# A change to a kernel

A Trainium2 kernel in Tile. Each change is traced through the code before it is run; then its result is given, and at the end why.

## The inputs

From the reference program:

~~~python
D_MODEL = 1024
BATCH = 1
SEQ = 1024
DEPTH = 1
RWKV_HEADS = 8
RWKV_HD = 64
RWKV_W = RWKV_HEADS * RWKV_HD
DECAY_LORA = 64
ICLR_LORA = 64
VRES_LORA = 32
GATE_LORA = 128
LNX_EPS = 64e-5
SB_HEADS = 8
SB_HD = 64
SB_W = SB_HEADS * SB_HD
SB_BLOCK = 128
MEM_LEN = 256
MEM_HEADS = 4
MEM_HD = 128
MEM_W = MEM_HEADS * MEM_HD
N_BRANCH = 3
BRANCH_W = 512
D_FF = 2816
CONV_W = 3
NORM_EPS = 1e-6
RWKV_SPLITS = (RWKV_W, RWKV_W, RWKV_W, DECAY_LORA, ICLR_LORA, GATE_LORA)
RWKV_COLS = sum(RWKV_SPLITS)
IN_COLS = RWKV_COLS + 3 * SB_W + MEM_W + N_BRANCH * D_MODEL
kernel_name = "hybrid_rwkv7_stickbreak_memxattn_convffn"
~~~

The reference program's inputs, by name, type and shape:

~~~text
x: float32 [1, 1024, 1024]
mem: float32 [1, 256, 1024]
norm1_g: float32 [1, 1024]
w_in: float32 [1, 1024, 6912]
shift_mu: float32 [1, 1792]
decay_w0: float32 [1, 512]
decay_w2: float32 [1, 64, 512]
iclr_a0: float32 [1, 512]
iclr_a2: float32 [1, 64, 512]
gate_g2: float32 [1, 128, 512]
k_k: float32 [1, 512]
k_a: float32 [1, 512]
r_k: float32 [1, 8, 64]
lnx_g: float32 [1, 512]
lnx_b: float32 [1, 512]
vres_v0: float32 [0, 512]
vres_v1: float32 [0, 512, 32]
vres_v2: float32 [0, 32, 512]
sb_q_norm_g: float32 [1, 64]
sb_k_norm_g: float32 [1, 64]
mem_norm_g: float32 [1, 1024]
w_mem_kv: float32 [1, 1024, 1024]
mem_q_norm_g: float32 [1, 128]
mem_k_norm_g: float32 [1, 128]
w_branch: float32 [1, 3, 512, 1024]
w_out: float32 [1, 1024, 1024]
norm2_g: float32 [1, 1024]
w_up: float32 [1, 1024, 5632]
conv_w: float32 [1, 3, 5632]
conv_b: float32 [1, 5632]
w_down: float32 [1, 2816, 1024]
~~~

## The kernel

This version passes the check below. Parts that the changes do not touch are left out, as marked.

~~~python
import functools
import itertools
import math
from contextlib import ExitStack
import numpy as np
import concourse.bass as bass
import concourse.tile as tile
from concourse import mybir
from concourse._compat import with_exitstack
F32 = mybir.dt.float32
F32R = mybir.dt.float32r
BF16 = mybir.dt.bfloat16
# ... lines 13 to 15 left out
T = 1024
# ... lines 17 to 19 left out
NG = NC // 2
# ... lines 21 to 26 left out
PCOLS = {}
# ... lines 28 to 38 left out
for _name, _w in (("ident", 128), ("blk", 128), ("ones", 128), ("mm", 128), ("ind", 2)):
# ... lines 40 to 42 left out
class Trunk:
    def __init__(self, ctx, tc, I, out):
        self.ctx, self.tc, self.nc, self.I, self.out = ctx, tc, tc.nc, I, out
# ... lines 46 to 49 left out
    def nm(self, s):
        self.uid += 1
        return f"{s}_{self.uid}"
    def t4(self, tag="w4", dt=F32, n=1024):
        pool = self.pool_a if tag in ("A", "it") else self.pool_w
        return pool.tile([128, n], dt, name=self.nm(tag), tag=tag, bufs=self.bufs_w[tag])
    def ps(self, tag="g"):
        return self.pool_ps.tile([128, 512], F32, name=self.nm(tag), tag=tag, bufs=self.bufs_p[tag])
    def small(self, tag, shape, dt=F32, bufs=2):
        return self.pool_s.tile(shape, dt, name=self.nm(tag), tag=tag, bufs=bufs)
    def par(self, name, i=0, n=1):
        o, _ = PCOLS[name]
        return self.params[:, o + i : o + i + n]
    def load_w(self, src, after=None):
# ... lines 64 to 87 left out
    def mm3(self, outs, w, x, first, last):
        for pi, (a, b) in enumerate(((0, 0), (0, 1), (1, 0))):
            for h, o in enumerate(outs):
                self.mmul(o, w[a], x[b][h], start=(first and pi == 0), stop=(last and pi == 2))
    def proj(self, src):
        w = self.split_w(src)
        out = [self.ps("mm"), self.ps("mm")]
# ... lines 95 to 98 left out
    def transpose(self, out, in_):
        n = in_.shape[0]
        self.pinned(self.nc.tensor.transpose(out, in_, self.ident[:n, :n]))
    def pinned(self, ins):
        if self.pin:
            self.tc.keep_in_program_order(ins)
            if self.strict:
                self.behind(ins, self.last_fixed.get(ins.ins.engine))
            self.last_fixed[ins.ins.engine] = ins
        return ins
# ... lines 109 to 113 left out
    def mmul(self, *a, **k):
        self.pinned(self.nc.tensor.matmul(*a, **k))
    def colsum(self, out, sq, ones, start=True, stop=True):
        for q in (0, 64):
            self.mmul(out[q : q + 64], sq[:, q : q + 64], ones, start=start, stop=stop)
    def setup(self):
        nc, tc = self.nc, self.tc
        E = self.ctx.enter_context
        self.pool_c = E(tc.tile_pool(name="const", bufs=1))
        self.bufs_p = {"mm": 4, "g": 4}
        self.pool_ps = E(tc.tile_pool(name="psum", bufs=4, space=bass.MemoryType.PSUM))
        self.pool_d = E(tc.tile_pool(name="dram", bufs=1, space=bass.MemoryType.DRAM))
        self.pool_wt = E(tc.tile_pool(name="weights", bufs=2))
# ... lines 127 to 133 left out
        self.ident, self.blk, self.ones = kon("ident"), kon("blk"), kon("ones")
        self.mm_mask, self.ind = kon("mm"), kon("ind")
# ... lines 136 to 138 left out
        self.td = self.pool_d.tile([2, NG, 2, 64, 2, 128], F32, name="td")
        self.yd = self.pool_d.tile([3, 4, 128, 1024], F32, name="yd")
# ... lines 141 to 147 left out
    def consts(self):
        nc = self.nc
        self.half = self.pool_c.tile([128, 16], F32, name="half")
        nc.vector.memset(self.half, -0.5)
# ... lines 152 to 158 left out
    def rsqrt(self, out, ss, n, scale, eps, fixed=False):
# ... lines 160 to 164 left out
        nc.gpsimd.tensor_tensor(out, t[:, :n], self.half[:, :n], ALU.pow)
    def startup(self):
# ... lines 167 to 171 left out
        pi = self.ps("g")
        for _ in range(13):
            self.mmul(pi, idle[:, :128], idle[:, :512], start=True, stop=True)
# ... lines 175 to 179 left out
        def load_x():
            k = len(xr)
            xr.append(load(nc.sync, self.t4("at"), self.I["xT"][k * 128 : (k + 1) * 128, :]))
# ... lines 183 to 250 left out
        pps = [[self.ps(t), self.ps(t)] for t in ("mm", "mm", "g")]
        opened = set()
        def product(k, i, parts=((0, 0), (0, 1), (1, 0))):
            ks = slice(k * 128, (k + 1) * 128)
            for a, b in parts:
                for h, o in enumerate(pps[i]):
                    self.mmul(o, ws[i][a][:, ks], self.xin(k)[b][h], start=i not in opened, stop=(k == 7 and (a, b) == (1, 0)))
# ... lines 258 to 274 left out
        return self.shifted(4, "at", pps[2])
    def row_norm(self, sq):
        nc = self.nc
        pst = self.ps("g")
# ... lines 279 to 288 left out
        self.rex = self.t4("at")
        for j in range(8):
            nc.scalar.activation(self.rex[:, j * 128 : (j + 1) * 128], self.ones, AF.Copy, scale=self.rsc[:, j : j + 1])
    def row_spread(self):
        for h, pt in enumerate(self.bcast_heads(self.rex)):
            self.nc.scalar.activation(self.rbc[:, h * 512 : (h + 1) * 512], pt, AF.Copy)
# ... lines 295 to 309 left out
    def finish_tails(self):
        while self.tails:
            self.tails.pop(0)()
# ... lines 313 to 322 left out
    def bcast_heads(self, ex):
        out = []
        for h in range(2):
            pt = self.ps("g")
            for j in range(4):
                self.transpose(pt[:, j * 128 : (j + 1) * 128], ex[:, (h * 4 + j) * 128 : (h * 4 + j + 1) * 128])
            out.append(pt)
        return out
    def head_ss(self, sq):
        nc = self.nc
        pst = self.ps("g")
# ... lines 334 to 343 left out
    def shift_item(self, ti, out, name):
        w = self.split_w(self.I["w_in"][ti])
        yield
        pp = [self.ps("mm"), self.ps("mm")]
# ... lines 348 to 355 left out
        out.append(self.shifted(ti, "at", pp))
# ... lines 357 to 361 left out
    def rwkv_prep(self, p, krv, need):
# ... lines 363 to 369 left out
        if p == 0:
            for _ in range(6):
# ... lines 372 to 375 left out
        for hs in halves:
            pa, pu = self.ps("g"), self.ps("g")
            self.mmul(pa, lora[64:128, cs], wa[64:128, hs], start=True, stop=True)
            self.mmul(pu, lora[0:64, cs], wa[0:64, hs], start=True, stop=True)
            act(a[:, hs], pa, AF.Sigmoid, bias=self.par("a0", p))
            act(su[:, hs], pu, AF.Sigmoid, bias=self.par("w0", p))
# ... lines 382 to 384 left out
        act(kp, a, AF.Identity, scale=self.par("k_a", p), bias=self.omka[:, p : p + 1])
        yield
        yield
        cc = Q = su
        self.pinned(nc.vector.tensor_tensor_scan(cc, self.seg, su, 0.0, ALU.mult, ALU.add))
# ... lines 390 to 396 left out
        nc.gpsimd.tensor_tensor(inv, mx, self.half[:, :16], ALU.pow)
        g = self.t4("qk")
        for hs in halves:
            pgh = self.ps("g")
            self.mmul(pgh, lora[:, 512 + p * 128 : 512 + (p + 1) * 128], self.sg[:, hs], start=True, stop=True)
            act(g[:, hs], pgh, AF.Copy)
        act(P, cc, AF.Exp, scale=-EXPM, bias=self.offs[:, 0:1])
        pc = self.pc[p]
        act(pc, cc.rearrange("p (c s) -> p c s", c=NC)[:, :, 63], AF.Exp, scale=-EXPM)
        act(Q, cc, AF.Exp, scale=EXPM, bias=self.offs[:, 1:2])
        for _ in range(3):
# ... lines 408 to 413 left out
        for h, hs in enumerate(halves):
            pt = self.ps("g")
            for j in range(4):
                self.transpose(pt[:, j * 128 : (j + 1) * 128], v[:, (h * 4 + j) * 128 : (h * 4 + j + 1) * 128])
            act(vt[:, hs], pt, AF.Copy)
# ... lines 419 to 430 left out
        for hs in halves:
            pbs.append(self.ps("g"))
            self.mmul(pbs[-1], self.blk, rk[:, hs], start=True, stop=True)
        for hs, bc in zip(halves, bcs):
# ... lines 435 to 437 left out
        def chain(h, out):
            hs = halves[h]
            bk, ra = self.t4("qk"), self.t4("qk")
            out.extend((bk, ra))
            bk4, ra4 = (x.rearrange("p (c u s) -> p c u s", c=8, u=2) for x in (bk, ra))
# ... lines 443 to 445 left out
            self.spill(p, h, 0, ra, nc.sync)
# ... lines 447 to 452 left out
        def gram(h, bk, ra):
            pms = []
            for f in range(2):
                pm = [self.ps("g"), self.ps("g")]
                for c in range(4):
                    o = (f * 4 + c) * 128
                    for h2 in range(2):
                        q = slice(h2 * 64, h2 * 64 + 64)
                        self.mmul(pm[h2][:, c * 128 : (c + 1) * 128], bk[q, o : o + 128], ra[q, o : o + 128], start=True, stop=True)
                pms.append(pm)
            for f, pm in enumerate(pms):
                mt = self.t4("at")
# ... lines 465 to 471 left out
                for h2 in range(2):
                    i0 = p * 32 + h2 * 16 + h * 8 + f * 4
                    nc.sync.dma_start(self.mad[i0 : i0 + 4].rearrange("c s t -> s c t"), mt4[64 - h2 * 64 : 128 - h2 * 64, :, h2, 64:128])
# ... lines 475 to 482 left out
        def turned(h, bp):
            bt = self.t4("at")
            for f in range(2):
                pt = self.ps("g")
                for c in range(4):
                    self.transpose(pt[:, c * 128 : (c + 1) * 128], bp[:, (f * 4 + c) * 128 : (f * 4 + c + 1) * 128])
                act(bt[:, f * 512 : (f + 1) * 512], pt, AF.Copy)
            self.spill(p, h, 256, bt, nc.scalar)
# ... lines 491 to 493 left out
        bp = decayed(0, u0[0])
        for hs, pb in zip(halves, pbs):
            tt(bon[:, hs], pb, v[:, hs], ALU.mult)
        yield
        stt(bon, bon, self.par("lnx_b", p), g, ALU.add, ALU.mult)
        act(g, g, AF.Copy, scale=self.par("lnx_g", p))
        nc.sync.dma_start(self.ggd[p, 1], bon)
        nc.scalar.dma_start(self.ggd[p, 0], g)
        yield
        yield from gram(0, *u0)
        rest = chain(1, u1)
        next(rest)
        yield
        turned(0, bp)
        next(rest)
        yield
        next(rest)
        yield
        bp = decayed(1, u1[0])
        yield
        yield
        yield from gram(1, *u1)
        yield
        turned(1, bp)
        nc.gpsimd.dma_start(self.inst[p * 32 : p * 32 + 32], self.mad[p * 32 : p * 32 + 32])
        yield
    def inverse(self):
        nc = self.nc
        X = self.inst
        for s in range(1, 63):
            n = 63 - s
            tmp = self.t4("it")
            tv = tmp[:, : s * n].rearrange("p (j t) -> p j t", j=s)
            self.pinned(nc.vector.tensor_tensor(tv, X[:, 0:s, s : s + 1].to_broadcast([128, s, n]), X[:, s : s + 1, s + 1 : 64].to_broadcast([128, s, n]), ALU.mult))
            yield
            self.pinned(nc.vector.tensor_tensor(X[:, 0:s, s + 1 : 64], X[:, 0:s, s + 1 : 64], tv, ALU.add))
            yield
        nc.vector.memset(X.rearrange("p s t -> p (s t)")[:, 0 : 64 * 64 : 65], 1.0)
        for p in range(4):
# ... lines 533 to 539 stand in the diff
        nc = self.nc
        self.y = [self.t4("qk") for _ in range(4)]
        uv, v1 = self.t4("ys", n=512), self.t4("v1", n=256)
        U = [uv[:, :256], uv[:, 256:]]
        nc.gpsimd.memset(U[0], 0.0)
        hq = [slice(0, 64), slice(64, 128)]
        heads = [(p, h2) for p in range(4) for h2 in range(2)]
        Ls, VTs, Vs = {}, {}, {}
        norm = iter(())
        def load(g, p, what="LV"):
            if "L" in what:
                last = (g * 4 + p) % 8 == 7
                Ls[g, p] = self.t4("it", n=1080)[:, :1024] if last else self.t4("at")
                nc.sync.dma_start(Ls[g, p], self.scr[p, g])
            if "V" in what and p % 2 == 0:
                V2 = Vs[g, p // 2] = self.t4("qk")
                for h2 in range(2):
                    nc.sync.dma_start(V2[hq[h2], h2 * 256 : h2 * 256 + 256], self.vd[p // 2, h2, g].rearrange("s c i -> s (c i)"))
                nc.sync.dma_start(V2[:, 512:768], self.td[p // 2, g].rearrange("h s p i -> (h s) (p i)"))
                for i in range(2):
                    VTs[g, p + i] = [V2[:, h2 * 256 + i * 128 : h2 * 256 + i * 128 + 128] for h2 in range(2)], V2[:, 512 + i * 128 : 640 + i * 128]
        for p in range(4):
            load(0, p, "L")
        yield
        for p in range(0, 4, 2):
            load(0, p, "V")
        yield
        for p in range(4):
            load(1, p)
        yield
        bA, bW, bY, bS = (self.ps("g") for _ in range(4))
        col = [slice(p * 64, p * 64 + 64) for p in range(4)]
        two = lambda x: x.rearrange("p (i c) -> p i c", i=2)
        def chunk(c):
            g, cc = c // 2, c % 2
            us = []
            for p in range(4):
                L, (V, TT) = Ls[g, p], VTs[g, p]
                us.append((
                    U[c % 2][:, col[p]], L[:, cc * 128 : (cc + 1) * 128], L[:, 256 + cc * 128 : 256 + (cc + 1) * 128],
                    L[:, 512 + cc * 256 : 512 + (cc + 1) * 256], [v[:, cc * 64 : (cc + 1) * 64] for v in V],
                    TT[:, cc * 64 : (cc + 1) * 64]))
            return us
# ... lines 583 to 592 stand in the diff
        yield
# ... lines 594 to 600 stand in the diff
                    dst = Vs[g, i][q, h2 * 256 : h2 * 256 + 256].rearrange("p (i c) -> p i c", i=2)[:, :, cc * 64 : cc * 64 + 64]
                    self.pinned(nc.scalar.activation(dst, two(bW[q, i * 128 : i * 128 + 128]), AF.Copy))
            if c < NC - 1:
                four = lambda x: x.rearrange("p (i c) -> p i c", i=4)
                self.pinned(nc.vector.tensor_tensor(
                    four(U[1 - c % 2]), four(U[c % 2]), self.pcs[:, :, c : c + 1].to_broadcast([128, 4, 64]), ALU.mult))
            yield
            next(norm, None)
            if c < NC - 1:
                for p, (_, _, bt, _, wv, _) in enumerate(us):
                    for h2, q in enumerate(hq):
                        self.mmul(bS[q, col[p]], bt[:, q], wv[h2], start=True, stop=True)
# ... lines 613 to 626 stand in the diff
            if cc and g + 2 < NG:
                for p in range(4):
                    load(g + 2, p)
            for _ in range(2):
                next(norm, None)
            if c in (3, 7, 11, 13, 15):
                for _ in norm:
                    pass
                norm = self.norm_part(*{3: (0, 2), 7: (2, 4), 11: (4, 6), 13: (6, 7), 15: (7, 8)}[c])
                next(norm)
            if c == 13:
                self.gs = [self.load_gg(p) for p in range(2)]
            yield
        for _ in range(3):
            next(norm)
        self.norm = norm
    def norm_part(self, g0, g1):
        nc = self.nc
        nm, vs = self.small("hn", [128, 16]), self.small("hn", [128, 16])
        nh = 2 * (g1 - g0)
        ys = [y[:, g0 * 128 : g1 * 128] for y in self.y]
        for p, y in enumerate(ys):
            self.pinned(nc.vector.tensor_reduce(nm[:, p * nh : (p + 1) * nh], y.rearrange("p (g i) -> p g i", i=64), AX.X, ALU.add))
        self.pinned(nc.vector.tensor_scalar(nm[:, : 4 * nh], nm[:, : 4 * nh], -1.0 / 64, None, ALU.mult))
        yield
        groups = [(y[:, j * 64 : (j + 1) * 64], p * nh + j) for p, y in enumerate(ys) for j in range(nh)]
        for i in range(0, 4 * nh, 4):
            for y, j in groups[i : i + 4]:
                junk = self.small("jk", [128, 80], bufs=1)[:, :64]
                self.pinned(nc.scalar.activation(junk, y, AF.Square, bias=nm[:, j : j + 1], accum_out=vs[:, j : j + 1]))
            yield
        rs = self.small("hf", [128, 16], bufs=4)
        self.rsqrt(rs[:, : 4 * nh], vs[:, : 4 * nh], 4 * nh, 1.0 / 64, 64e-5, g0 == 7)
        yield
        for _ in range(0 if g0 == 7 else 3 if nh == 4 else 2):
            yield
        for i in range(2):
            for y, j in groups[i * 2 * nh : (i + 1) * 2 * nh]:
                self.pinned(nc.vector.tensor_scalar(y, y, nm[:, j : j + 1], rs[:, j : j + 1], ALU.add, ALU.mult))
            yield
    def group_norm(self):
        nc = self.nc
        gs = self.gs + [self.load_gg(2), self.load_gg(3, True)]
        hl = [(self.t4("qk", F32R), self.t4("A", F32R)) for _ in range(4)]
        self.yhl = hl
        def turn(p, h):
            hs, (gg, bg), y = slice(h * 512, (h + 1) * 512), gs[p], self.y[p]
            pt = self.ps("g")
            for j in range(4):
                self.transpose(pt[:, j * 128 : (j + 1) * 128], y[:, (h * 4 + j) * 128 : (h * 4 + j + 1) * 128])
            nc.vector.tensor_tensor(gg[:, hs], pt, gg[:, hs], ALU.mult)
# ... lines 678 to 691 left out
        for _ in range(4):
# ... lines 693 to 697 left out
    def load_gg(self, p, last=False):
        gg, bg = self.t4("at"), self.t4("it", n=1080)[:, :1024] if last else self.t4("at")
# ... lines 700 to 702 left out
    def sb_v(self):
# ... lines 704 to 706 left out
        def item(jg, kt):
            hi, lo = self.split_w(self.I["w_v"][kt])
            yield
            if kt == 0:
                out[jg] = [self.ps("mm") for _ in range(4)]
            def mm(kk, j):
# ... lines 713 to 715 left out
                for pi, (a, b) in enumerate(((self.xhi, hi), (self.xlo, hi), (self.xhi, lo))):
                    self.mmul(out[jg][j], a[k][:, js], b[:, w], start=(k == 0 and pi == 0), stop=(k == 7 and pi == 2))
            for i in range(4):
                for e in range(2):
                    if kt == 3:
                        mm(e, i)
                    else:
                        mm(i // 2, i % 2 * 2 + e)
                if kt == 3:
                    jj = jg * 4 + i
                    if i % 2 == 0:
                        raw = self.t4("at" if jg else "w4")
                    nc.scalar.activation(raw[:, (jj % 2) * 512 : (jj % 2 + 1) * 512], out[jg][i], AF.Copy, scale=self.rsc[:, jj : jj + 1])
                    if i % 2:
                        b = jj // 2 * 256 + 1
                        nc.scalar.dma_start(self.vsd[b : b + 256].rearrange("(e s) c -> s e c", e=2), raw.rearrange("s (e c) -> s e c", e=2))
                        self.raw.append(raw)
                if i == 2:
                    self.finish_tails()
                    self.settle()
                yield
        return [item(jg, kt) for jg in range(2) for kt in range(4)]
    def differ(self):
        nc = self.nc
        vl8 = self.t4("ys", n=512)
        self.smask = self.t4("at")
        nc.gpsimd.memset(self.smask[:, :896], 0.0)
        nc.sync.dma_start(self.smask[:, 896:], self.I["sb"])
        for i in range(4):
            v = self.t4("A")
            nc.sync.dma_start(v.rearrange("s (e c) -> s e c", e=2), self.vsd[i * 256 : i * 256 + 256].rearrange("(e s) c -> s e c", e=2))
            self.v.append(v)
        nc.sync.dma_start(vl8[0:8], self.vsd[128 : T + 1 : 128])
        self.vlast = vl8
    def difference(self, i):
        self.pinned(self.nc.vector.tensor_tensor(self.v[i], self.v[i], self.raw[i], ALU.subtract))
    def spread_last(self):
        nc, vl8 = self.nc, self.vlast
        self.vlast = self.small("jk", [128, 80], bufs=1)[:, :32]
# ... lines 755 to 761 stand in the diff
        n = 8 * nh
        t = self.small("hn", [128, 16])
        v3 = lambda x: x[:, :n].rearrange("p (j h) -> p j h", j=8)
        b3 = lambda x: x.unsqueeze(2).to_broadcast([128, 8, nh])
        nc.vector.tensor_tensor(v3(t), v3(pst), b3(self.rsc2), ALU.mult)
        f = self.small("hf", [128, 16], bufs=4)
        self.rsqrt(f[:, :n], t[:, :n], n, 1.0 / (width * fold * fold), 1e-6 / (fold * fold))
        if neg is not None:
            nc.gpsimd.tensor_tensor(v3(neg), v3(f), b3(self.rscn), ALU.mult)
            return neg
        nc.gpsimd.tensor_tensor(v3(f), v3(f), b3(self.rsc), ALU.mult)
        return f
    def proj_item(self, src, fin, hook={}):
        w = self.split_w(src)
        yield
        out = [self.ps("mm"), self.ps("mm")]
        for k in range(8):
            ks = slice(k * 128, (k + 1) * 128)
            self.mm3(out, [a[:, ks] for a in w], self.xin(k), k == 0, k == 7)
            if k == 4:
                self.close_gates()
            if k in hook:
                hook[k]()
            if k < 7 or self.strict:
                yield
        fin(out)
        if not self.strict:
            yield
    def close_gates(self):
        while self.open_gates:
            self.open_gates.pop(0)()
    def stream(self, items):
        gens = [i for i in items if not callable(i)]
        started = [0]
        def start(n):
            while started[0] <= min(n, len(gens) - 1):
                next(gens[started[0]])
                started[0] += 1
# ... lines 800 to 825 left out
        st = {}
# ... lines 827 to 870 left out
            st["f"] = self.head_norm(self.head_ss(st["q"][0]), 2, SBD, SBD ** -0.5, nf)
        w = self.I["w_in"]
        hooks = {1: lambda: k_split(1), 3: q_ss, 4: lambda: q_split(0), 6: lambda: q_split(1)}
        kq = {4: k_bc, 5: lambda: k_split(0)} if p else {5: k_bc, 6: lambda: k_split(0)}
        kh = {} if p else {k: functools.partial(self.difference, k - 3) for k in (3, 4, 5, 6)}
        return self.proj_item(w[18 + p], k_fin, kh), k_ss, self.proj_item(w[14 + p], q_fin, kq), hooks
    def sb_attn(self, qk, need):
        nc = self.nc
        units = [(p, half, h2, half * 4 + bb) for p in range(4) for h2 in range(2) for half in range(2) for bb in range(4)]
        st = {}
        def front(u):
            p, half, h2, b = units[u]
            need(f"sb{p}")
            S, K, KL, nf = qk[p]
            W = (b + 1) * 128
            ts = slice(b * 128, (b + 1) * 128)
            sn = self.t4("at", n=1024)
            for w0 in range(0, W, 512):
                w1 = min(w0 + 512, W)
                pz = self.ps("g")
                self.mmul(pz[:, : w1 - w0], S[h2][:, ts], K[h2][:, w0:w1], start=True, stop=False)
                self.mmul(pz[:, : w1 - w0], S[h2][:, ts], KL[h2][:, w0:w1], start=False, stop=True)
                i = 2 * b + h2
                self.pinned(nc.scalar.activation(sn[:, w0:w1], pz[:, : w1 - w0], AF.Sigmoid, scale=nf[:, i : i + 1]))
            st[u] = sn
        def weigh(u):
            W = (units[u][3] + 1) * 128
            sn = st[u]
            self.pinned(nc.vector.tensor_tensor_scan(sn[:, :W][:, ::-1], sn[:, :W][:, ::-1], self.smask[:, 1024 - W :][:, ::-1], 1.0, ALU.mult, ALU.max))
        def mid(u):
            b = units[u][3]
            W = (b + 1) * 128
            at, sn = self.t4("at"), st[u]
            st[u] = at
            for w0 in range(0, W, 512):
                w1 = min(w0 + 512, W)
                pt = self.ps("g")
                for o in range(w0, w1, 128):
# ... lines 909 to 941 stand in the diff
                    back(u - 6)
                if u < len(units):
                    front(u)
                yield
            elif u < len(units):
                front(u)
            if 2 <= u < len(units) + 2:
                mid(u - 2)
            if u < len(units):
                weigh(u)
            yield
            if u % 2:
                yield
    def mem_kv(self):
        nc = self.nc
        mhi, mlo, sqs, st = [], [], [], {}
        def load():
            i = len(sqs)
            st["raw"] = self.t4()
            nc.sync.dma_start(st["raw"], self.I["memT"][:, i * 1024 : (i + 1) * 1024])
        def prep():
            i = len(sqs)
            raw, sq = st.pop("raw"), self.t4()
            hi, lo = self.t4("qk", F32R), self.t4("qk", F32R)
            self.pinned(nc.scalar.activation(sq, raw, AF.Square))
            for kk in range(4):
                ks = slice(kk * 256, (kk + 1) * 256)
                g = self.par("memg", i * 4 + kk)
                self.pinned(nc.scalar.activation(hi[:, ks], raw[:, ks], AF.Copy, scale=g))
                nc.vector.scalar_tensor_tensor(lo[:, ks], raw[:, ks], g, hi[:, ks].bitcast(F32), ALU.mult, ALU.subtract)
            mhi.append(hi)
            mlo.append(lo)
            sqs.append(sq)
        def ss(j):
            if j == 0:
                st["ss"] = self.ps("g")
            pst = st["ss"]
            for k in range(8):
# ... lines 980 to 991 left out
        def mv(kt):
            whi, wlo = self.split_w(self.I["w_mv"][kt])
            yield
            if kt == 0:
                st["pv"] = [self.ps("mm"), self.ps("mm")]
            pv = st["pv"]
            for kk in range(2):
                k = kt * 2 + kk
                ws = slice(kk * 512, (kk + 1) * 512)
                for j in range(2):
                    js = slice(j * 128, (j + 1) * 128)
                    for pi, (a, w) in enumerate(((mhi, whi), (mlo, whi), (mhi, wlo))):
                        self.mmul(pv[j], mx(a, k, js), w[:, ws], start=(k == 0 and pi == 0), stop=(k == 7 and pi == 2))
# ... lines 1005 to 1012 left out
        def mk(h):
            w = self.split_w(self.I["w_mk"][h])
            yield
            if h == 0:
                st["k"] = self.t4("at"), self.t4("at")
            sq, kr = st["k"]
            hs = slice(h * 256, (h + 1) * 256)
            pk = self.ps("mm")[:, :256]
# ... lines 1021 to 1029 left out
        def behind(n, gen, f):
            for i, _ in enumerate(gen):
# ... lines 1032 to 1037 left out
    def mem_kss(self):
        nc = self.nc
        sq, kr, rm, rm2 = self.mk
        pst = self.ps("g")
# ... lines 1042 to 1055 left out
    def mem_kbc(self):
        nc = self.nc
        kr, ex = self.mk
        for i in range(2):
            hs = slice(i * 512, (i + 1) * 512)
            pt = self.ps("g")
            for j in range(4):
                self.transpose(pt[:, j * 128 : (j + 1) * 128], ex[:, (i * 4 + j) * 128 : (i * 4 + j + 1) * 128])
            nc.vector.tensor_tensor(kr[:, hs], kr[:, hs], pt, ALU.mult)
        self.vm = self.t4("at")
# ... lines 1066 to 1074 left out
    def mem_q(self, h, out, hook):
        nc = self.nc
        st = []
# ... lines 1078 to 1086 left out
        def ss():
            sq, qhi, qlo = st
            pst = self.ps("g")
# ... lines 1090 to 1093 left out
    def mem_attn(self, mq, need):
# ... lines 1095 to 1097 left out
        def front(v):
# ... lines 1099 to 1101 left out
            e = self.t4("at")
            sm = self.small("sm", [128, 4])
            for b2 in range(2):
                pz = self.ps("g")
# ... lines 1106 to 1110 left out
                self.pinned(nc.vector.tensor_reduce(mxt, pz.rearrange("p (u m) -> p u m", u=2), AX.X, ALU.max))
# ... lines 1112 to 1114 left out
                for u in range(2):
                    o = (b2 * 2 + u) * 256
                    self.pinned(nc.scalar.activation(
                        e[:, o : o + 256], pz[:, u * 256 : (u + 1) * 256], AF.Exp, bias=nb[:, u : u + 1],
# ... lines 1119 to 1124 left out
        def mid(v):
            e, pT, pL = es[v], self.t4("at", F32R), self.t4("at", F32R)
            for j in range(2):
                pt = self.ps("g")
                for b in range(4):
                    self.transpose(pt[:, b * 128 : (b + 1) * 128], e[:, b * 256 + j * 128 : b * 256 + (j + 1) * 128])
                js = slice(j * 512, (j + 1) * 512)
                self.pinned(nc.scalar.activation(pT[:, js], pt, AF.Copy))
                self.pinned(nc.vector.tensor_tensor(pL[:, js], pt, pT[:, js].bitcast(F32), ALU.subtract))
            es[v] = pT, pL
        def back(v):
            h, i = units[v]
            pT = es.pop(v)
            y = self.t4("ys", n=512)
            py = self.ps("mm")
            for j in range(2):
                o = j * 512 + h * 128
                self.mm3([py], [t[:, o : o + 128] for t in self.vm], [[t[:, j * 512 : (j + 1) * 512]] for t in pT], j == 0, j == 1)
            self.pinned(nc.scalar.activation(y, py, AF.Copy))
            nc.scalar.dma_start(self.yd[2, h, :, i * 512 : (i + 1) * 512], y)
# ... lines 1145 to 1153 left out
    def load_y(self, b, st):
        nc = self.nc
        ys, out = [], []
        st["y"] = out
        def first():
            for k in range(4):
                ys.append(self.t4("A", F32R))
                nc.sync.dma_start(ys[k].bitcast(F32), self.yd[b, k])
        def split(k):
            if k == 0:
                st["hi"] = self.pool_a.tile([128, 4, 1024], F32R, name=self.nm("yhi"), tag="inst")
            hi, y = st["hi"][:, k], ys[k]
# ... lines 1166 to 1172 left out
    def branch_item(self, b, d, st, first):
# ... lines 1174 to 1183 left out
        pp = [self.ps("mm"), self.ps("mm")]
# ... lines 1185 to 1189 left out
        g = st.pop(("g", d))
# ... lines 1191 to 1197 left out
        st = {}
# ... lines 1199 to 1205 left out
    def load_wo(self, k):
        slots = ["qk"] * 4 + ["at"] * 4 + ["it", "sp"] + ["qk"] * 4 + ["at"] * 2
        hl = [self.pool_l.tile([128, 1024], F32R, name="wo_sp", tag="sp", bufs=1) if s == "sp" else self.t4(s, F32R) for s in slots[2 * k : 2 * k + 2]]
        self.wo.append(self.split_raw(self.load_w(self.I["w_out"][k], self.last_go if k > 3 else None), *hl, k > 3))
    def branch_last(self):
# ... lines 1211 to 1215 left out
        self.mg0 = [[mg(f"mg0_{i}_{k}", [128, 2, 512]) for k in range(4)] for i in range(2)]
        self.mg1 = [[[mg(f"mg1_{i}_{t}_{k}", [128, 4, 256]) for k in range(2)] for t in range(2)] for i in range(2)]
        rest = []
        go = {}
        def load(d):
            if d < 8:
                go[d] = self.t4("at"), self.t4()
# ... lines 1223 to 1225 left out
        for d in range(8):
# ... lines 1227 to 1229 left out
            g, o = go.pop(d)
            pp = [self.ps("mm"), self.ps("mm")]
            if d == 0:
                for h in range(2):
                    for i, (a, b) in enumerate(((0, 0), (1, 0), (0, 1))):
                        for k in range(4):
                            self.mmul(pp[h], w[a][:, k * 256 : k * 256 + 128], y[k][b][:, h * 512 : (h + 1) * 512],
# ... lines 1237 to 1245 left out
            while rest:
                rest.pop(0)()
            for h in range(2):
# ... lines 1249 to 1254 left out
                for hi, lo, ts in parts:
                    nc.scalar.activation(hi, g[:, ts], AF.Copy)
                    rest.append(lambda lo=lo, x=g[:, ts], hi=hi: self.pinned(nc.vector.tensor_tensor(lo, x, hi.bitcast(F32), ALU.subtract)))
        while rest:
            rest.pop(0)()
        self.pin = False
    def out_proj(self):
# ... lines 1262 to 1266 left out
        raw1 = [self.t4("A").rearrange("p (k t) -> p k t", k=2) for _ in range(4)]
        def mm(tts, hooks={}):
            pp = [[self.ps("mm"), self.ps("mm")] for _ in tts]
            for k in range(8):
                for tt, o in zip(tts, pp):
# ... lines 1272 to 1299 left out
        def spread(tt, sq):
            tl = slice((tt % 4) * 128, (tt % 4 + 1) * 128)
            for kb in range(2):
                pt = self.ps("g")
                for kk in range(4):
                    k = kb * 4 + kk
                    self.transpose(pt[:, kk * 128 : (kk + 1) * 128], sq[:, k * 128 : (k + 1) * 128])
                for kk in range(4):
                    k = kb * 4 + kk
                    dst = raw0[:, k, tl] if tt < 4 else raw1[k // 2][:, k % 2, tl]
                    src = pt[:, kk * 128 : (kk + 1) * 128]
                    if kk < 2:
                        self.pinned(nc.scalar.activation(dst, src, AF.Copy, scale=self.par("g2", k)))
                    else:
                        self.pinned(nc.vector.tensor_scalar(dst, src, self.par("g2", k), None, ALU.mult))
        def halves(j):
            return [raw0[:, 2 * j : 2 * j + 2], raw0[:, 4 + 2 * j : 6 + 2 * j], raw1[j], raw1[2 + j]]
        def sums(t0, t1, parts=(0, 1)):
            ts = slice(t0, t1)
            tt = lambda *a: self.pinned(nc.vector.tensor_tensor(*a, ALU.subtract))
            for part in parts:
                for j in range(2):
                    b11, b21, b12, b22 = (x[:, :, ts] for x in halves(j))
                    if part == 0:
                        tt(b11, b12, b11)
                        tt(t2[j][:, :, ts], b22, b11)
                    else:
                        tt(b12, b22, b12)
                        tt(b21, t2[j][:, :, ts], b21)
        def high(name, src, ts=slice(0, 512), js=(0, 1)):
            for j in js:
                self.pinned(nc.scalar.activation(self.B[name][0][j][:, :, ts], src[j][:, :, ts], AF.Copy))
        def low(name, src, eng, ts=slice(0, 512), js=(0, 1)):
            for j in js:
                hi, lo = self.B[name][0][j][:, :, ts], self.B[name][1][j][:, :, ts]
                self.pinned(eng.tensor_tensor(lo, src[j][:, :, ts], hi.bitcast(F32), ALU.subtract))
        def operand(name, pool, tag, **kw):
            self.B[name] = [[pool.tile([128, 2, 512], F32R, name=f"B{name}_{i}_{j}", tag=tag, **kw) for j in range(2)] for i in range(2)]
        def late(tt):
            spread(tt, sqs.pop(tt))
# ... lines 1340 to 1353 left out
        t2 = [self.pool_wt.tile([128, 2, 512], F32, name=self.nm("t2"), tag="wr", bufs=2) for _ in range(2)]
# ... lines 1355 to 1371 left out
        first = mm((0, 1))
        w1 = weights(0, "at")
        for tt in range(2):
            sqs[tt] = norm(tt, first[tt])
        for tt in range(2, 8):
            self.pin = tt == 7
            pp = mm((tt,), {3: (0,), 6: (1,)} if tt == 2 else {4: (tt - 1,)})[0]
# ... lines 1379 to 1390 left out
    def up_phase(self, raws, t2, operand, high, low, late, sums):
# ... lines 1392 to 1400 left out
        def g_all(f):
            if f != 1:
                return [inst[:, j] for j in range(4)]
            if f not in g_of:
                ts = [self.pool_l.tile([128, 2, 512], F32, name=self.nm("ga"), tag="l4") for _ in range(2)]
                g_of[f] = [ts[j // 2][:, j % 2] for j in range(4)]
            return g_of[f]
        side = {1: "11", 2: "21", 3: "22", 4: "T4", 5: "T1", 6: "T2", 7: "T3"}
        pairs = [(o + 2 * f, f, o > 0) for f in range(NF // 2) for o in (0, NF)]
        W, st = {}, {}
        def load(n):
            if n < len(pairs):
                tag, m = ("rw", pairs[n][0]) if n % 2 else ("wr", pairs[n][0])
                pool = self.pool_r if n % 2 else self.pool_wt
                W[n] = [pool.tile([128, 1024], F32, name=self.nm(tag), tag=tag, bufs=2) for _ in range(2)]
# ... lines 1416 to 1453 left out
        def prep3(n):
# ... lines 1455 to 1458 left out
            if n:
                W.pop(n)
                del st[n, "s"]
                st[n, 3] = hl(st.pop((n, "s4")), self.pool_l, ("l4", "l4"), 512, n < 3, engine(n)[1])
        def product(n, i, bank, first, last):
            w, b = st.pop((n, i)), self.B[side[i]]
            for k in range(4):
                ks = slice(k * 128, (k + 1) * 128)
                for pi, (u, v) in enumerate(((0, 0), (0, 1), (1, 0))):
                    self.mmul(
                        bank, w[u][:, ks], b[v][k // 2][:, k % 2], start=(first and k == 0 and pi == 0),
                        stop=(k == 3 and pi == 2), skip_group_check=not first)
        def bank():
            return self.ps("mm")
# ... lines 1473 to 1480 left out
        def conv_half(n, i, u, sg, h):
            m = pairs[n][0] + i
            c = self.ps("g")
            keep = self.pinned if n == 0 else lambda ins: None
            keep(nc.scalar.activation(c, u[:, 2 + h * 512 : 514 + h * 512], AF.Identity, scale=self.par("cw2", m), bias=self.par("cb", m)))
# ... lines 1486 to 1494 left out
        def conv(n, i, u):
            sg = None if pairs[n][2] else self.pool_l.tile([128, 2, 512], F32, name=self.nm("sg"), tag="sp", bufs=1)
            hs = [conv_half(n, i, u, sg, h) for h in range(2)]
            for g in hs * 3 if n == 0 else [g for g in hs for _ in range(3)]:
# ... lines 1499 to 1518 left out
        def step(n, i):
# ... lines 1520 to 1526 left out
            elif i == 2:
                A = st.pop((n, "A"))
# ... lines 1529 to 1542 left out
            elif i == 7:
                Bk = st.pop((n, "B"))
                product(n, 7, Bk, False, True)
                if n == 0:
                    v = st[n, "u2"]
                    self.pinned(nc.vector.tensor_tensor(v[:, L2], Bk, st.pop((n, "p1")), ALU.add))
# ... lines 1549 to 1552 left out
                keep(nc.vector.tensor_tensor(v[:, L2], Bk, st.pop((n, "p1")), ALU.add))
# ... lines 1554 to 1557 left out
            elif i in (4, 41):
                if i == 4:
                    step(n, 40)
                Dk = st.pop((n, "D"))
                v = st[n, "u2"]
                nc.vector.tensor_tensor(v[:, L2], v[:, L2], Dk, ALU.subtract)
                if n == 0:
                    return st.pop((n, "u2"))
                if n + 1 < len(pairs):
                    conv(n, 1, st.pop((n, "u2")))
            elif i == 3:
                C = st.pop((n, "C"))
                product(n, 3, C, False, True)
                u = st.pop((n, "u1"))
# ... lines 1572 to 1574 left out
                if n + 1 == len(pairs):
                    conv(n, 1, st.pop((n, "u2")))
# ... lines 1577 to 1583 left out
        def u1_first(n):
            A = st.pop((n, "A"))
# ... lines 1586 to 1588 left out
        hi = lambda name, ts: high(name, src[name], ts)
        lo = lambda name, ts, eng=nc.vector: low(name, src[name], eng, ts)
# ... lines 1591 to 1621 left out
        st[0, 3] = hl(self.early[3][:, R], self.pool_l, ("l4", "l4"), 512, True, nc.vector)
# ... lines 1623 to 1667 left out
    def down_phase(self):
# ... lines 1669 to 1673 left out
        us = [self.pool_wt.tile([128, 2, 512], F32, name=self.nm("u23"), tag="wl", bufs=2) for _ in range(2)]
        U = [us[tt // 2][:, tt % 2] for tt in range(4)]
# ... lines 1676 to 1707 left out
        def residual(half, n, tt):
            return self.x2d[half * 4 + tt, :, n * 512 : (n + 1) * 512]
        def xtiles(half, n):
# ... lines 1711 to 1713 left out
            for tt in range(4):
                nc.sync.dma_start(x[tt], residual(half, n, tt))
            return x
        def put(half, n, tt, src, eng=nc.scalar, cols=slice(0, 512)):
            row = half * 4 + tt
            cs = slice(n * 512 + cols.start, n * 512 + cols.stop)
            self.pinned(eng.dma_start(self.out[0, row * 128 : (row + 1) * 128, cs], src))
        puts, sums = [], []
        add = lambda o, a, b, op=ALU.add: self.pinned(nc.vector.tensor_tensor(o, a, b, op))
        def complete(tt):
            for half, n, x, terms in sums:
                for y in terms:
                    add(x[tt], x[tt], y[tt])
                puts.append((half, n, tt, x[tt]))
# ... lines 1728 to 1733 left out
        def drain(i, banks):
# ... lines 1735 to 1738 left out
            for tt, p in enumerate(banks):
# ... lines 1740 to 1765 left out
        banks = {"mm": [], "g": []}
        for s, (i, f) in enumerate(steps):
            tag = "mm" if i in (1, 6, 7, 2) else "g"
            if f == 0 and i not in (5, 7):
                banks[tag] = [self.ps(tag) for _ in range(4)]
            A, Wt = ready.pop(s)
            for tt in range(4):
                tl = slice(tt * 128, (tt + 1) * 128)
                for pi, (u, v) in enumerate(((0, 0), (0, 1), (1, 0))):
                    self.mmul(banks[tag][tt], A[:, u, tl], Wt[:, v], start=(f == 0 and pi == 0 and i not in (5, 7)),
                              stop=(f == NP - 1 and pi == 2), skip_group_check=i in (5, 7))
# ... lines 1777 to 1784 left out
            if s in (2, 4):
                self.last_sums.pop(0)()
# ... lines 1787 to 1789 left out
            if f == NP - 1:
                drain(i, banks[tag])
# ... lines 1792 to 1805 left out
    def run(self):
# ... lines 1807 to 1810 left out
        self.pool_a = sr.enter_context(tc.tile_pool(name="ap", bufs=1, side="right"))
        self.bufs_w = {"w4": 3, "A": 4, "qk": 9, "at": 9, "ys": 1, "v1": 1, "it": 1}
# ... lines 1813 to 1816 left out
        drain = lambda g: [None for _ in g]
        chain = itertools.chain
        self.pool_w = sw.enter_context(tc.tile_pool(name="w1", bufs=1, side="right"))
        krv, qk, mq = ([[] for _ in range(4)] for _ in range(3))
# ... lines 1821 to 1827 left out
        zero = self.t4("ys", n=512)
# ... lines 1829 to 1834 left out
        gate = lambda hook={}: self.gate_item(*gq.pop(0), hook)
# ... lines 1836 to 1851 left out
        def pumped():
            due = 0
            for _ in self.stream(items):
# ... lines 1855 to 1888 left out
        self.pool_l = sl.enter_context(tc.tile_pool(name="l4", bufs=16))
        self.branch_last()
        sums = self.out_proj()
        sw.close()
        self.bufs_r = {"u": 3, "p1": 2}
        self.pool_r = sr.enter_context(tc.tile_pool(name="ff", bufs=2, side="right", reuse_waits="tile"))
# ... lines 1895 to 1898 left out
def layout(inputs):
    f = lambda a: np.ascontiguousarray(np.asarray(a))
    g = {k: np.asarray(v) for k, v in inputs.items()}
    col = lambda a, n: a.reshape(n, 128).T
    w_in = g["w_in"][0]
    cw = g["conv_w"][0]
    par = np.concatenate([
        col(g["norm1_g"][0], 8), col(g["shift_mu"][0], 14), col(g["decay_w0"][0], 4), col(g["iclr_a0"][0], 4),
        col(g["k_k"][0], 4), col(g["k_a"][0], 4), col(g["r_k"][0].reshape(-1), 4), col(g["lnx_g"][0], 4), col(g["lnx_b"][0], 4),
        np.tile(g["sb_q_norm_g"][0], 2)[:, None], np.tile(g["sb_k_norm_g"][0], 2)[:, None], col(g["mem_norm_g"][0], 8),
        g["mem_q_norm_g"][0][:, None], g["mem_k_norm_g"][0][:, None], col(g["norm2_g"][0], 8),
        col(cw[0], 44), col(cw[1], 44), col(cw[2], 44), col(g["conv_b"][0], 44)], axis=1)
# ... lines 1911 to 1915 left out
    put("ident", np.eye(128))
# ... lines 1917 to 1919 left out
    mm = np.where(i[None, :] < 64, s <= t, s < t)
    put("mm", mm)
    put("ind", (i[:, None] // 64 == np.arange(2)[None, :]))
    tiles = lambda w, n: w.reshape(8, 128, n, 128).transpose(2, 1, 0, 3).reshape(n, 128, 1024)
    rows = lambda w: w.reshape(4, 2, 128, 512).transpose(0, 2, 1, 3).reshape(4, 128, 1024)
    wkv = g["w_mem_kv"][0]
    return {
# ... lines 1927 to 1934 left out
        "w_v": f(rows(w_in[:, 2816:3328])),
        "lora": f(np.concatenate([np.concatenate([g["decay_w2"][0], g["iclr_a2"][0]], axis=0), g["gate_g2"][0]], axis=1)),
        "w_mk": f(tiles(wkv[:, :512], 4)),
        "w_mv": f(rows(wkv[:, 512:])),
# ... lines 1939 to 1944 left out
    I = {k: nc.dram_tensor(f"in_{k}_dram", a.shape, mybir.dt.from_np(a.dtype), kind="ExternalInput").ap() for k, a in arrays.items()}
# ... lines 1946 to 1956 left out
~~~

## The check

Each version is built for the chip and then run in the instruction-level simulator with its race detector on. The run must end, and the outputs must be finite and agree with the reference within bounds. A version can fail by a data race, a semaphore race, a deadlock, NaN or inf, wrong values, a read of memory that it has not written, or a refusal by the build. The simulator fills memory that was never written with NaN and refuses most reads of bytes that still belong to an earlier tile. Tile gives a tile its slot at its first write; tiles of one tag take their slots in the order in which the code first writes them, while other ready work may be reordered; a deadlock over slots is found when the kernel is built. The race detector takes semaphore waits and drains, with what follows from them, as order. Queue order serves between TensorE's matmuls and transposes, except in the row-tile case below; on another engine it does not order a compute instruction's write after an earlier compute instruction's read, whatever the distance. It also counts as data races, when nothing orders them, two engines on one PSUM bank and 32-partition quadrant, reads included; two matmuls from different row tiles of one tiling mode into one bank and quadrant; and two Pool instructions in which different Q7 cores both read or both write the same 16 partitions, the cores being counted from each operand's start partition. A wait on an engine's compute instruction covers its earlier compute instructions. Most reads of SBUF or PSUM bytes last written under another tensor's name are refused, padding included.

## Change 1, to the kernel above

~~~diff
--- before.py
+++ after.py
@@ -533,7 +533,7 @@
             for h2 in range(2):
                 for cc in range(2):
                     i0 = p * 32 + h2 * 16 + cc
-                    nc.gpsimd.dma_start(self.td[p // 2, :, h2, :, p % 2, cc * 64 : cc * 64 + 64], X[i0 : i0 + 15 : 2])
+                    nc.gpsimd.dma_start(self.td[p // 2, :, h2 ^ p % 2, :, p % 2, cc * 64 : cc * 64 + 64], X[i0 : i0 + 15 : 2])
                     for _ in range(3):
                         yield
     def stage2(self):
@@ -583,10 +583,10 @@
         def head(c, us):
             for p, h2 in heads:
                 _, _, _, M, wv, _ = us[p]
-                self.mmul(bA[hq[h2], col[p]], M[hq[h2], h2 * 128 + 64 : h2 * 128 + 128], wv[h2][hq[h2]], start=(p == 0), stop=True, skip_group_check=(p > 0))
+                self.mmul(bA[hq[h2 ^ p % 2], col[p]], M[hq[h2], h2 * 128 + 64 : h2 * 128 + 128], wv[h2][hq[h2]], start=(p == 0), stop=True, skip_group_check=(p > 0))
             for p, h2 in heads if c else ():
                 Up, ra = us[p][:2]
-                self.mmul(bA[hq[h2], col[p]], ra[hq[h2], 64:128], Up[hq[h2]], start=False, stop=True, skip_group_check=True)
+                self.mmul(bA[hq[h2 ^ p % 2], col[p]], ra[hq[h2], 64:128], Up[hq[h2]], start=False, stop=True, skip_group_check=True)
             self.pinned(nc.vector.tensor_copy(v1, bA[:, :256]))
         us = chunk(0)
         head(0, us)
@@ -594,7 +594,8 @@
         for c in range(NC):
             g, cc = c // 2, c % 2
             for p, h2 in heads:
-                self.mmul(bW[hq[1 - h2], col[p]], us[p][5][hq[h2]], v1[hq[h2], col[p]], start=True, stop=True)
+                q = hq[h2 ^ p % 2]
+                self.mmul(bW[hq[1 - h2], col[p]], us[p][5][q], v1[q, col[p]], start=True, stop=True)
             for i in range(2):
                 for h2 in range(2):
                     q = hq[1 - h2]
@@ -613,14 +614,14 @@
                 un = U[1 - c % 2]
                 self.pinned(nc.vector.tensor_tensor(un, un, bS[:, :256], ALU.add))
             for p, (_, _, _, M, wv, _) in enumerate(us):
-                for h2, q in enumerate(hq):
-                    self.mmul(bY[q, col[p]], M[:, h2 * 128 : h2 * 128 + 64], wv[h2], start=(p == 0), stop=True, skip_group_check=(p > 0))
+                for h2 in range(2):
+                    self.mmul(bY[hq[h2 ^ p % 2], col[p]], M[:, h2 * 128 : h2 * 128 + 64], wv[h2], start=(p == 0), stop=True, skip_group_check=(p > 0))
             for p, h2 in heads if c else ():
                 Up, ra = us[p][:2]
-                self.mmul(bY[hq[h2], col[p]], ra[hq[h2], 0:64], Up[hq[h2]], start=False, stop=True, skip_group_check=True)
+                self.mmul(bY[hq[h2 ^ p % 2], col[p]], ra[hq[h2], 0:64], Up[hq[h2]], start=False, stop=True, skip_group_check=True)
             for p, h2 in heads:
                 self.pinned(nc.scalar.activation(
-                    self.y[p][cc * 64 : cc * 64 + 64, g * 128 + h2 * 64 : g * 128 + h2 * 64 + 64], bY[hq[h2], col[p]], AF.Copy))
+                    self.y[p][cc * 64 : cc * 64 + 64, g * 128 + h2 * 64 : g * 128 + h2 * 64 + 64], bY[hq[h2 ^ p % 2], col[p]], AF.Copy))
             if c < NC - 1:
                 us = chunk(c + 1)
                 head(c + 1, us)
@@ -755,7 +756,9 @@
         pt = self.ps("g")
         for u in range(8):
             for e in range(2):
-                self.mmul(pt[e * 64 : e * 64 + 64, u * 4 : u * 4 + 4], vl8[0:8, u * 64 : u * 64 + 64], self.ident[0:8, e:8:2], start=True, stop=True)
+                pick = self.ident[0:8, 0:8].rearrange("p (a b) -> p a b", a=2)[:, :, slice(1, 3) if e else slice(0, 4, 3)]
+                o = pt[e * 64 : e * 64 + 64, u * 4 : u * 4 + 4].rearrange("p (a b) -> p a b", a=2)
+                self.mmul(o, vl8[0:8, u * 64 : u * 64 + 64], pick, start=True, stop=True)
         nc.vector.tensor_copy(self.vlast, pt[:, :32])
     def head_norm(self, pst, nh, width, fold, neg=None):
         nc = self.nc
@@ -909,33 +912,28 @@
                     self.transpose(pt[:, o - w0 : o - w0 + 128], sn[:, o : o + 128])
                 self.pinned(nc.scalar.activation(at[:, w0:w1], pt[:, : w1 - w0], AF.Copy))
         def back(u):
-            for v in (u, u + 2):
-                values(v)
-        def values(u):
             p, half, h2, b = units[u]
-            ats = [st.pop(u + i) for i in range(2)]
-            if b % 4 == 0:
-                st["py"] = self.ps("mm")
-            py = st["py"]
-            ts = slice(b % 4 * 64, b % 4 * 64 + 128)
-            for j in range(b + 2):
-                vo = (j % 2) * 512 + p * 128 + h2 * 64
-                for i, at in enumerate(ats):
-                    if j <= b + i:
-                        self.mmul(
-                            py[i * 64 : i * 64 + 64, ts], self.v[j // 2][:, vo : vo + 64], at[:, j * 128 : (j + 1) * 128],
-                            start=(j == 0), stop=(j == b + i))
-            if b % 4 == 2:
-                q = slice(h2 * 64, h2 * 64 + 64)
-                y = self.t4("ys", n=512)
-                for i in range(2):
-                    rows = slice(i * 64, i * 64 + 64)
-                    for bb in range(2):
-                        o, bi = (2 * bb + i) * 128, (2 * p + h2) * 4 + half * 2 + bb
-                        nc.scalar.activation(
-                            y[q, o : o + 128], py[rows, bb * 128 : bb * 128 + 128], AF.Identity,
-                            bias=self.vlast[rows, bi : bi + 1])
-                nc.scalar.dma_start(self.yd[1, p, q, half * 512 : (half + 1) * 512], y[q])
+            ats = [st.pop(u + i) for i in range(4)]
+            py = self.ps("mm")
+            sides = ((0, 3), (1, 2))
+            runs = [[(w, j) for w in side for j in range(b + w + 1)] for side in sides]
+            for pair in zip(*runs):
+                for i, (w, j) in enumerate(pair):
+                    vo = (j % 2) * 512 + p * 128 + h2 * 64
+                    ts = slice(w // 2 * 128, w // 2 * 128 + 128)
+                    self.mmul(
+                        py[i * 64 : i * 64 + 64, ts], self.v[j // 2][:, vo : vo + 64], ats[w][:, j * 128 : (j + 1) * 128],
+                        start=(j == 0), stop=(j == b + w))
+            q = slice(h2 * 64, h2 * 64 + 64)
+            y = self.t4("ys", n=512)
+            for i, side in enumerate(sides):
+                rows = slice(i * 64, i * 64 + 64)
+                for w in side:
+                    bi = (2 * p + h2) * 4 + half * 2 + w // 2
+                    nc.scalar.activation(
+                        y[q, w * 128 : w * 128 + 128], py[rows, w // 2 * 128 : w // 2 * 128 + 128], AF.Identity,
+                        bias=self.vlast[rows, bi : bi + 1])
+            nc.scalar.dma_start(self.yd[1, p, q, half * 512 : (half + 1) * 512], y[q])
         for u in range(len(units) + 4):
             if u % 2 == 0:
                 if u >= 6 and u % 4 == 2:
~~~

### Trace

1. The diff, hunk by hunk.
 - `inverse`: the DRAM tensor `td` gets its half index `h2 ^ p % 2` instead of `h2`.
 - `stage2.head`: both matmul groups into PSUM tile `bA` now write partitions `hq[h2 ^ p % 2]`; their row operands are unchanged.
 - Chunk loop, `bW`: operands come from `q = hq[h2 ^ p % 2]`, and the output stays at `hq[1 - h2]`.
 - `bY`: output half `h2 ^ p % 2` for both groups, and for the ScalarE read.
 - `spread_last`: `pick` selects other identity columns; output viewed as [64, 2, 2].
 - `sb_attn.back`: four units in one `py` tile (tag "mm"), sides (0, 3) and (1, 2), one `y` of tag "ys".

2. `td`. Shape is [2, NG, 2, 64, 2, 128]. The destination `[p // 2, :, h2 ^ p % 2, :, p % 2, 64 cols]` is [NG, 64, 64], and `X[i0 : i0 + 15 : 2]` names 8 rows of 64 by 64. For p=0 the halves are 0, 1; for p=1 they are 1, 0, in the other `p % 2` column block. Every block is still written once. The load `"h s p i -> (h s) (p i)"` therefore puts head h2 of an odd p in partitions `hq[1 - h2]` of its columns. No hole and no double write.

3. Values through `bA`, `v1`, `bW`. For p=1, h2=0 the product lands in `bA[64:128, col[1]]`; `v1` copies all 128 partitions; the `bW` matmul then takes `us[1][5][64:128]` and `v1[64:128, col[1]]`, which by step 2 is head 0's inverse with head 0's vector. The output stays `hq[1]`, which the copy into `Vs` reads as `q = hq[1 - h2]`. Arithmetic pairs up for odd p as for even p.

4. `has_written` bits in `bA`. p=0 issues `start=True` on both halves, so the bits of all four quadrants are cleared; p=1..3 write other columns with `start=False` and overwrite. The second group, for c>0, adds onto set columns. Swapping halves for odd p leaves these flags sound.

5. Which row tile writes which quadrants of `bA`? The row tile follows the operands' start partition, `hq[h2]`; the column tile follows the output's, as the Trainium skill's TensorE page states. Order of `heads`:
 - (0,0): rows 0-63, output partitions 0-63.
 - (0,1): rows 64-127, output 64-127.
 - (1,0): rows 0-63, output 64-127.
 - (1,1): rows 64-127, output 0-63.
 - (2,0) and (2,1) as p=0; (3,0) and (3,1) as p=1.
Before the diff the output half was `hq[h2]`, so each half of the bank had one row tile only. Now (0,1) and (1,0) are neighbours in the queue, from row tiles 64 and 0, both with K=64 and 64 output columns, and both write quadrants 2 and 3 of the one `bA` bank.

6. Does anything order (0,1) before (1,0)? They are consecutive `self.mmul` calls; `pinned` keeps program order and, where strict, issue order behind the last instruction. No other engine's instruction comes between them: `self.pinned(nc.vector.tensor_copy(v1, bA[:, :256]))` is after both loops. The columns differ (`col[0]`, `col[1]`), but columns do not matter: the Trainium skill's PSUM page says different row tiles may not access one bank at the same time and that software must synchronise them, with two such writes into one bank and quadrant raising the collision. Queue order serves between TensorE's matmuls and transposes, except between writes from different row tiles of one tiling mode into one bank and quadrant. Nothing printed closes the suspicion; it stands already in `head(0, us)`, the first chunk.

7. `bW`, first trip c=0. (0,0): rows `hq[0]`, output `hq[1]`. (1,0): rows `hq[1]`, output `hq[1]`. Likewise (0,1) gives rows 64-127 to 0-63 and (1,1) gives rows 0-63 to 0-63. Earlier the row tile was `hq[h2]` and the output `hq[1 - h2]`, one row tile per half. The same conflict repeats in a second bank, every chunk through c=15.

8. `bY`. The first group uses all 128 rows of `M`, one row tile, so its moved half conflicts with no second row tile within that group. The second group, for c>0, uses `ra[hq[h2], 0:64]` and writes `hq[h2 ^ p % 2]`: (0,1) and (1,0) again meet in quadrants 2 and 3 from rows 64 and 0. The ScalarE read takes the matching half, so the values are the right head's.

9. `spread_last`. Identity columns 0..7 as two groups of four; e=0 picks 0, 3, 4, 7 and e=1 picks 1, 2, 5, 6. Column `u * 4 + half * 2 + k` of rows 0-63 thus holds blocks w=0, 3, and of rows 64-127 w=1, 2. `back` reads `bi = (2 * p + h2) * 4 + half * 2 + w // 2`, giving k=0 for w=0, 1 and k=1 for w=3, 2. They agree. All operands start at partition 0 with eight rows, so one row tile.

10. `back`. It is called with u a multiple of 4, so b is 0 or 4. Run lengths are (b+1)+(b+4) and (b+2)+(b+3), both 2b+5, so `zip` drops nothing: 5 for b=0 and 13 for b=4. On side (0, 3), w=0 finishes before w=3's `start` clears the bits of its two quadrants, and w=0's data stays; side (1, 2) is alike in the other half. Here K is 128 throughout, so no row tiles differ. Every column of `y[q]`, `w * 128` for w=0..3, is written before the DMA. One `py` and one `y` per four units, as before.

11. Weighing. Index arithmetic of all hunks holds and no operand looks illegal to the build. What remains is steps 5 to 8: unordered matmuls from row tiles 0 and 64 of the 64-row mode into the same bank and quadrants, on every schedule, first in `head(0, us)`. The forecast is that the race detector reports a PSUM conflict in `bA`; finite and correct values would not save it.

Verdict before the run: it fails with a data race (chance of passing: 4 in 100).

### Result

The version failed with a data race.

~~~text
PsumBankConflict: PSUM bank conflict (core 0): PE WRITE(g_1276_7091) and the earlier PE WRITE(g_1276_7091) both use PSUM bank 0, partitions 64-95, and nothing orders them: the earlier instruction is PE instruction #4093 and engine PE is only synchronized with PE instructions through #4061. PSUM collision: two Tensor Engine matmuls from different row tiles (stationary operands at SBUF partitions 64 and 0, tiling mode 64x64) write the same PSUM bank quadrant (partitions 64-127 and 64-127) without ordering. The PE array runs different row tiles of one tiling mode concurrently; on trn2 this is NRT error 1004 (PSUM_COLLISION) at 4 or more fp32 columns per matmul and silently wrong sums at 1-2 columns.
Prior Instruction I-7096 :  PE Matmult wait:S[DMAHW3_49]>=448 out=[dt.float32@g_1276_7091_set+32768:[[512, 64], [1, 64]]] in=[dt.float32@qk_1259_7018_set+65792:[[1024, 64], [1, 64]], dt.float32@at_1241_6858_set+66240:[[1024, 64], [1, 64]]] start_tensor_calc=True stop_tensor_calc=True tile_size=(64, 64) tile_position=(64, 64) 
Current Instruction I-7097 :  PE Matmult wait:S[DMAHW0_49]>=496 out=[dt.float32@g_1276_7091_set+32832:[[512, 64], [1, 64]]] in=[dt.float32@qk_1259_7018_set+128:[[1024, 64], [1, 64]], dt.float32@at_1242_6860_set+576:[[1024, 64], [1, 64]]] start_tensor_calc=False stop_tensor_calc=True tile_size=(64, 64) tile_position=(0, 64) 
~~~

## Trying a fix

Steps 5 and 6 found it: prior I-7096 is head (0,1), stationary rows 64 at position (64, 64); current I-7097 is (1,0), position (0, 64). Both write partitions 64-127 of g_1276_7091, `bA`. Steps 7 and 8 add `bW` and `bY`. Each row tile needs its own bank, within four tiles.

~~~diff
--- before.py
+++ after.py
@@ -568,7 +568,9 @@
             load(1, p)
         yield
-        bA, bW, bY, bS = (self.ps("g") for _ in range(4))
+        bX, bY = ([self.ps("g") for _ in range(2)] for _ in range(2))
+        bS = bX[0][:, 256:512]
         col = [slice(p * 64, p * 64 + 64) for p in range(4)]
-        two = lambda x: x.rearrange("p (i c) -> p i c", i=2)
+        ca = [slice(p // 2 * 64, p // 2 * 64 + 64) for p in range(4)]
+        cw = [slice(128 + p // 2 * 64, 192 + p // 2 * 64) for p in range(4)]
         def chunk(c):
             g, cc = c // 2, c % 2
@@ -584,9 +586,10 @@
             for p, h2 in heads:
                 _, _, _, M, wv, _ = us[p]
-                self.mmul(bA[hq[h2 ^ p % 2], col[p]], M[hq[h2], h2 * 128 + 64 : h2 * 128 + 128], wv[h2][hq[h2]], start=(p == 0), stop=True, skip_group_check=(p > 0))
+                self.mmul(bX[h2][hq[h2 ^ p % 2], ca[p]], M[hq[h2], h2 * 128 + 64 : h2 * 128 + 128], wv[h2][hq[h2]], start=(p < 2), stop=True, skip_group_check=(p > 1))
             for p, h2 in heads if c else ():
                 Up, ra = us[p][:2]
-                self.mmul(bA[hq[h2 ^ p % 2], col[p]], ra[hq[h2], 64:128], Up[hq[h2]], start=False, stop=True, skip_group_check=True)
-            self.pinned(nc.vector.tensor_copy(v1, bA[:, :256]))
+                self.mmul(bX[h2][hq[h2 ^ p % 2], ca[p]], ra[hq[h2], 64:128], Up[hq[h2]], start=False, stop=True, skip_group_check=True)
+            for h2 in range(2):
+                self.pinned(nc.vector.tensor_copy(v1[:, h2 * 128 : h2 * 128 + 128], bX[h2][:, :128]))
         us = chunk(0)
         head(0, us)
@@ -596,10 +599,10 @@
             for p, h2 in heads:
                 q = hq[h2 ^ p % 2]
-                self.mmul(bW[hq[1 - h2], col[p]], us[p][5][q], v1[q, col[p]], start=True, stop=True)
-            for i in range(2):
-                for h2 in range(2):
-                    q = hq[1 - h2]
-                    dst = Vs[g, i][q, h2 * 256 : h2 * 256 + 256].rearrange("p (i c) -> p i c", i=2)[:, :, cc * 64 : cc * 64 + 64]
-                    self.pinned(nc.scalar.activation(dst, two(bW[q, i * 128 : i * 128 + 128]), AF.Copy))
+                o = h2 * 128 + p // 2 * 64
+                self.mmul(bX[h2 ^ p % 2][hq[1 - h2], cw[p]], us[p][5][q], v1[q, o : o + 64], start=True, stop=True)
+            for p, h2 in heads:
+                q = hq[1 - h2]
+                o = h2 * 256 + p % 2 * 128 + cc * 64
+                self.pinned(nc.scalar.activation(Vs[g, p // 2][q, o : o + 64], bX[h2 ^ p % 2][q, cw[p]], AF.Copy))
             if c < NC - 1:
                 four = lambda x: x.rearrange("p (i c) -> p i c", i=4)
@@ -616,11 +619,11 @@
             for p, (_, _, _, M, wv, _) in enumerate(us):
                 for h2 in range(2):
-                    self.mmul(bY[hq[h2 ^ p % 2], col[p]], M[:, h2 * 128 : h2 * 128 + 64], wv[h2], start=(p == 0), stop=True, skip_group_check=(p > 0))
+                    self.mmul(bY[h2][hq[h2 ^ p % 2], ca[p]], M[:, h2 * 128 : h2 * 128 + 64], wv[h2], start=(p < 2), stop=True, skip_group_check=(p > 1))
             for p, h2 in heads if c else ():
                 Up, ra = us[p][:2]
-                self.mmul(bY[hq[h2 ^ p % 2], col[p]], ra[hq[h2], 0:64], Up[hq[h2]], start=False, stop=True, skip_group_check=True)
+                self.mmul(bY[h2][hq[h2 ^ p % 2], ca[p]], ra[hq[h2], 0:64], Up[hq[h2]], start=False, stop=True, skip_group_check=True)
             for p, h2 in heads:
                 self.pinned(nc.scalar.activation(
-                    self.y[p][cc * 64 : cc * 64 + 64, g * 128 + h2 * 64 : g * 128 + h2 * 64 + 64], bY[hq[h2 ^ p % 2], col[p]], AF.Copy))
+                    self.y[p][cc * 64 : cc * 64 + 64, g * 128 + h2 * 64 : g * 128 + h2 * 64 + 64], bY[h2][hq[h2 ^ p % 2], ca[p]], AF.Copy))
             if c < NC - 1:
                 us = chunk(c + 1)
~~~

Each `bX` and `bY` bank now receives 64-row matmuls from one row tile only, while the swapped output halves stay. `bX[0]` spans columns 0-127, 128-255 and 256-511; four tiles remain. Starting p=0 and p=1 clears both halves before accumulation. Risks are `head` taking two slots before its yield, the bank shared with `bS`, four more ScalarE copies per chunk, and a fault hidden in `back`. The values pair up, so passing is likely. Chance of passing: 80 in 100.

The patched version passed the check.

The run confirms that separate banks for the two row tiles end the conflict, and that the values agree; it was not run on a chip. This cures the fault and keeps the swapped halves. The sentence "Each row tile needs its own bank" holds for unordered matmuls of one tiling mode whose row tiles reach the same quadrants; in different quadrants, as in `bA` before the change, they may share one. The patch gives up an overlap: `bS` lies in `bX[0]`, so the first group of the next `head` into that bank must now wait for VectorE's read of it; the second group already did, through `un`. It also copies `bW`'s former contents in eight pieces. Splitting `bY` was not tested alone.

## Why change 1 failed

The rule is that TensorE queue order does not order two matmuls from different row tiles of one tiling mode, so they may not write one bank and quadrant unordered. It comes from the message and the Trainium skill's PSUM page. Before the change `hq[h2]` chose both rows and output of `bA`, so each half had one row tile.

A chip would be harmed: the writes have 64 fp32 columns, and both sources give error 1004 at 4 or more.

The trace in hindsight. Step 5 decided it by listing row tile against output half, and the run settles step 6's doubt about ordering. The further conflicts of step 7 (`bW`) and step 8 (second `bY` group) were not reached, since the check stopped in the first `head`; by the code they are real, and the patched version has neither, because `bX` and `bY` are split by row tile. Steps 9 and 10 hold too: the patched version keeps those hunks unchanged, and its outputs agree. Step 6 mentions `strict` ordering, whose `behind` is left out, but does not rest on it.

To carry over. When a change moves the output or the operands of matmuls that use fewer than the full 128 rows, list for each PSUM bank and quadrant the row tiles of one tiling mode that write it, and look for an order from a semaphore wait or a drain between any two that differ; disjoint columns and queue order do not count.
